# A change to a kernel

A Trainium2 kernel in raw Bass. Each change is traced through the code before it is run; then its result is given, and at the end why.

## The inputs

From the reference program:

~~~python
D_MODEL = 1024
BATCH = 1
SEQ = 1024
DEPTH = 2
DEC_BATCH = 8
DEC_SEQ = 1
PAST_LEN = 1024
PAGE_SIZE = 128
N_EVEN = (DEPTH + 1) // 2
N_ODD = DEPTH // 2
EPS = 1e-6
DN_HEADS = 4
DN_DK = 128
DN_DV = 128
DN_CONV = 4
DN_CHUNK = 64
SW_HEADS = 8
SW_KV_HEADS = 2
SW_GROUP = SW_HEADS // SW_KV_HEADS
SW_HD = 64
WINDOW = 128
GLA_HEADS = 4
GLA_DK = 128
GLA_DV = 256
GLA_RANK = 16
GLA_TAU = 16.0
GLA_CHUNK = 64
D_FF = 4 * D_MODEL
DN_QK = DN_HEADS * DN_DK
DN_V = DN_HEADS * DN_DV
DN_CONV_CH = 2 * DN_QK + DN_V
SW_Q = SW_HEADS * SW_HD
SW_KV = SW_KV_HEADS * SW_HD
EVEN_IN = DN_CONV_CH + DN_V + 2 * DN_HEADS + SW_Q + 2 * SW_KV
EVEN_MIX = DN_V + SW_Q
GLA_QK = GLA_HEADS * GLA_DK
GLA_V = GLA_HEADS * GLA_DV
ODD_IN = 2 * GLA_QK + 2 * GLA_V + GLA_RANK
kernel_name = "hybrid_deltanet_swa_gla_step"
_drawn_inputs = setup_inputs
def setup_inputs(seed: int = 0) -> dict:
    key = jax.random.key(seed)
    ks = iter(jax.random.split(key, 32))
    nrm = lambda shape, s: jax.random.normal(next(ks), shape, jnp.float32) * s
    return {
        "x_prompt": nrm((BATCH, SEQ, D_MODEL), 1.0),
        "x_sample": nrm((DEC_BATCH, DEC_SEQ, D_MODEL), 1.0),
        "state_dn": nrm((N_EVEN, DEC_BATCH, DN_HEADS, DN_DK, DN_DV), 0.1),
        "state_dn_conv": nrm((N_EVEN, DEC_BATCH, DN_CONV - 1, DN_CONV_CH), 1.0),
        "cache_swa_k": nrm((N_EVEN, DEC_BATCH, WINDOW, SW_KV_HEADS, SW_HD), 1.0),
        "cache_swa_v": nrm((N_EVEN, DEC_BATCH, WINDOW, SW_KV_HEADS, SW_HD), 1.0),
        "state_gla": nrm((N_ODD, DEC_BATCH, GLA_HEADS, GLA_DK, GLA_DV), 0.3),
        "norm_mix": 1.0 + nrm((DEPTH, D_MODEL), 0.02),
        "norm_mlp": 1.0 + nrm((DEPTH, D_MODEL), 0.02),
        "norm_final": 1.0 + nrm((D_MODEL,), 0.02),
        "even_w_in": nrm((N_EVEN, D_MODEL, EVEN_IN), D_MODEL ** -0.5),
        "dn_conv_w": nrm((N_EVEN, DN_CONV, DN_CONV_CH), DN_CONV ** -0.5),
        "dn_a_log": jnp.log(jax.random.uniform(next(ks), (N_EVEN, DN_HEADS), jnp.float32, 1.0, 16.0)),
        "dn_dt_bias": nrm((N_EVEN, DN_HEADS), 0.1),
        "dn_norm": 1.0 + nrm((N_EVEN, DN_DV), 0.02),
        "sw_sinks": nrm((N_EVEN, SW_HEADS), 0.5),
        "even_w_out": nrm((N_EVEN, EVEN_MIX, D_MODEL), EVEN_MIX ** -0.5),
        "gla_w_in": nrm((N_ODD, D_MODEL, ODD_IN), D_MODEL ** -0.5),
        "gla_w_gate_up": nrm((N_ODD, GLA_RANK, GLA_QK), GLA_RANK ** -0.5),
        "gla_b_gate": nrm((N_ODD, GLA_QK), 0.1),
        "gla_norm": 1.0 + nrm((N_ODD, GLA_DV), 0.02),
        "gla_w_out": nrm((N_ODD, GLA_V, D_MODEL), GLA_V ** -0.5),
        "mlp_w_up": nrm((DEPTH, D_MODEL, D_FF), D_MODEL ** -0.5),
        "mlp_w_down": nrm((DEPTH, D_FF, D_MODEL), D_FF ** -0.5),
    }
def setup_inputs(seed=0):
    import zlib
    import numpy as np
    out = dict(_drawn_inputs(seed))
    spreads = {}
    factors = {'norm_final': 8.147,
     'dn_norm': 5.963,
     'sw_sinks': 5.642,
     'gla_norm': 26.822,
     'norm_mlp': 2.699}
    for name, (base, spread) in spreads.items():
        noise = np.random.default_rng([zlib.crc32(name.encode()), seed]).standard_normal(out[name].shape)
        drawn = base * np.exp(spread * noise) if base else spread * noise
        out[name] = __import__('jax').numpy.asarray(drawn.astype(out[name].dtype))
    for name, factor in factors.items():
        out[name] = (out[name] * factor).astype(out[name].dtype)
    return out
~~~

## The kernel

This version passes the check below. Parts that the changes do not touch are left out, as marked.

~~~python
import concourse.bass as bass
from concourse import mybir
from contextlib import ExitStack
from dataclasses import dataclass
F32 = mybir.dt.float32
F32R = mybir.dt.float32r
U32 = mybir.dt.uint32
ALU = mybir.AluOpType
ACT = mybir.ActivationFunctionType
AX = mybir.AxisListType
P = 128
D = 1024
# ... lines 13 to 17 left out
HEADS = 4
# ... lines 19 to 29 left out
GDV = 256
# ... lines 31 to 71 left out
    def at(self, turn, name):
        return turn * len(self.names) + self.place[name]
# ... lines 74 to 107 left out
def make_plan(c):
# ... lines 109 to 124 left out
    def projection(half, layer, norm):
        c.first["proj", layer, half.name] = n["g"]
        if layer == 0:
            for slot, t0 in ((T_Q, 0), (T_K, 4), (T_V, 8)):
                for t in range(4):
                    tile(half, 0, "conv", t0 + t, cols_view(even, (t0 + t) * P), slot=slot + t, norm=norm,
# ... lines 131 to 195 left out
    c.before = {}
# ... lines 197 to 204 left out
def make(nc, es, ins, outs):
# ... lines 206 to 208 left out
    def at(name, shape, offset, dt=F32):
        return nc.alloc_sbuf_tensor_at(name, shape, dt, offset=offset)
# ... lines 211 to 214 left out
    c.at, c.sem = at, sem
    c.counted = {}
    def marks(name, names):
        if name not in c.counted:
            c.counted[name] = Marks(sem(name), names)
        return c.counted[name]
    c.marks = marks
# ... lines 222 to 235 left out
    c.gates = take("gate_consts", [8, 4])
# ... lines 237 to 255 left out
    c.ps = es.enter_context(nc.psum_tensor("ps", [P, 8, 512], F32))
# ... lines 257 to 282 left out
    bank = 2 * ((tile.g if g is None else g) % 2)
# ... lines 284 to 292 left out
    at, owed = -1, 0
# ... lines 294 to 317 left out
def setup_buffers(c):
    at = c.slot_at["b"](0)
    c.rows = c.at("prompt_rows", [P, NB, D], at)
# ... lines 321 to 326 left out
    (c.consts, c.turned, c.placed, c.gated) = map(c.sem, ("consts", "rows_turned", "rows_placed", "gates_made"))
def setup_sync(c, sp):
# ... lines 329 to 350 left out
    sp.dma_start(c.gates[0:4, 1:2], ins["dn_dt_bias"].rearrange("e h -> h e")).then_inc(c.gates_in, 16)
    sp.dma_start(c.gates[0:4, 2:3], ins["dn_a_log"].rearrange("e h -> h e")).then_inc(c.gates_in, 16)
    sp.dma_start(c.sinks[:], ins["sw_sinks"].rearrange("e h -> (e h)").partition_broadcast(P)).then_inc(c.gates_in, 16)
SETUP_CONSTS = 7
def setup_gpsimd(c, pool):
# ... lines 356 to 359 left out
    g.memset(c.gates[:], -1.0).then_inc(c.consts, 1)
    pool.wait_ge(c.consts, 4)
    g.memset(c.gates[0:4, 0:1], 1.0).then_inc(c.consts, 1)
    g.memset(c.gates[:, 1:2], 0.0).then_inc(c.consts, 1)
# ... lines 364 to 390 left out
def setup_tensor(c, pe):
# ... lines 392 to 394 left out
    c.nc.tensor.transpose(c.ps[:, 3, 0:V_ROWS], c.vrows[:], c.ident[0:V_ROWS, 0:V_ROWS]).then_inc(c.turned, 1)
    turn_rows(c, pe, 1)
def turn_rows(c, pe, k):
# ... lines 398 to 401 left out
        last = c.nc.tensor.transpose(c.ps[:, 4 + k % 4, b * P:(b + 1) * P], c.rows[:, b, k * P:(k + 1) * P], c.ident[:])
    last.then_inc(c.turned, 1)
# ... lines 404 to 408 left out
def setup_vector(c, dve):
    place_rows(c, dve, 0)
    dve.wait_ge(c.turned, 2)
    c.nc.vector.tensor_copy(c.vcols[:, 0:V_ROWS], c.ps[:, 3, 0:V_ROWS]).then_inc(c.placed, 1)
    split_lower(c, dve, c.nc.vector, c.tiles[0])
def place_rows(c, dve, k):
    dve.wait_ge(c.turned, k + 2 if k else 1)
# ... lines 416 to 485 left out
        bank, slot = 2 * (g % 2), g % 2
# ... lines 487 to 522 left out
        last = c.nc.tensor.matmul(c.ps[:, 2 * ((g + 1) % 2) + i, 0:half.width], c.ones[:], sums_buffer(c, norm)[:, half.cols(i)],
                                  start=True, stop=True)
# ... lines 525 to 527 left out
    bank = 2 * ((g + 1) % 2)
# ... lines 529 to 779 left out
        self.T = c.marks("late_turned", "x0 x1 x2 x3 x4 x5 x6 x7 s b")
        self.S = c.marks("late_placed", "x0 x1 x2 x3 x4 x5 x6 x7 s b")
        self.paces = [3] * 10
    def tensor(self, pe):
        c, t, S = self.c, self.c.nc.tensor, self.S
# ... lines 785 to 808 left out
        c, a, T = self.c, self.c.nc.scalar.activation, self.T
# ... lines 810 to 828 left out
class Turn:
    def __init__(self, marks, turn):
        self.marks, self.turn = marks, turn
    def __call__(self, name):
        return self.marks.done(self.turn, name)
    def at(self, name):
        return self.marks.sem, self.marks.at(self.turn, name)
class DeltaGates(Phase):
    def __init__(self, c, half, area, need):
        self.c, self.half, self.need = c, half, need
        n = half.n
        self.y, self.t1, self.mask = area("gate_in", [8, n]), area("gate_tmp", [8, n]), area("chunk_mask", [8, n])
        self.sq, self.r = area("unit_squares", [P, HEADS, n]), area("unit_factor", [P, n])
        turn = half.index
        self.T = Turn(c.marks("unit_by_tensor", "sum0 " + " ".join(f"wide{i}" for i in range(HEADS)) + " sum1 "
                              + " ".join(f"wide{i + HEADS}" for i in range(HEADS))), turn)
        self.S = Turn(c.marks("gate_by_scalar", "exp ln l0 e0 l1 e1"), turn)
        self.V = Turn(c.marks("gate_by_vector", "y low soft decay sum " + " ".join(f"u{i}" for i in range(8))), turn)
        self.G = Turn(c.marks("gate_by_gpsimd", "mask0 mask1 " + " ".join(f"s{i}" for i in range(8))), turn)
# ... lines 848 to 856 left out
        rows = self.c.proj[self.half.name][:, T_AB, :]
# ... lines 858 to 882 left out
    def tensor(self, pe):
# ... lines 884 to 888 left out
        for group in range(2):
# ... lines 890 to 902 left out
            for turn in range(half.pieces):
                pe.wait_ge(*self.S.at(f"e{group}"))
                for i in self.round(group, turn):
# ... lines 906 to 912 left out
                    last.then_inc(*self.T(f"wide{i}"))
# ... lines 914 to 920 left out
        c, half, bank = self.c, self.half, self.bank(i)
        return c.ps[:, bank, 0:half.width] if half.pieces == 1 else c.ps[:, bank:bank + 2, 0:half.width]
    def scalar(self, act):
# ... lines 924 to 926 left out
        else:
            act.wait_ge(c.gates_in, 48)
            a(c.gates[0:4, 2:3], c.gates[0:4, 2:3], ACT.Exp).then_inc(c.gated, 1)
        yield
        act.wait_ge(*self.V.at("low"))
        a(self.t1[:], self.t1[:], ACT.Exp).then_inc(*self.S("exp"))
        act.wait_ge(*self.S.at("exp"))
        a(self.t1[:], self.t1[:], ACT.Ln, bias=c.ones[0:8, 0:1]).then_inc(*self.S("ln"))
# ... lines 935 to 949 left out
    def vector(self, dve):
        c, v, half = self.c, self.c.nc.vector, self.half
        rows = c.proj[half.name][:, T_AB, :]
        y, t1, gs = self.y, self.t1, c.gates
# ... lines 954 to 963 left out
        v.scalar_tensor_tensor(out=t1[:], in0=y[:], scalar=-1.0, in1=y[:], op0=ALU.mult, op1=ALU.min
# ... lines 965 to 968 left out
        v.scalar_tensor_tensor(out=y[:], in0=y[:], scalar=0.0, in1=t1[:], op0=ALU.max, op1=ALU.add
# ... lines 970 to 977 left out
        for group in range(2):
            for turn in range(half.pieces):
                for i in self.round(group, turn):
                    dve.wait_ge(*self.T.at(f"wide{i}"))
# ... lines 982 to 1006 left out
class Delta(Phase):
    def __init__(self, c, half, area):
# ... lines 1009 to 1022 left out
        self.T = c.marks("delta_by_tensor", "cols g beta kn vn qk kk " + " ".join(f"x{n} y{n}" for n in levels)
                         + " ks v o d")
        self.S = c.marks("delta_by_scalar", "cols ecols egb bb dec rest " + " ".join(f"x{n}" for n in range(1, TOP))
                         + " x5 diagonal x6 v o")
        self.V = c.marks("delta_by_vector", "beg diff el rest att decb mt blocks part0 t0 n0 kdc vb "
                         + " ".join(f"inv{n}" for n in range(1, TOP)) + " first0 first1 t5 t6 past left s")
# ... lines 1029 to 1041 left out
    def gpsimd(self, pool):
        c, g, half = self.c, self.c.nc.gpsimd, self.half
        T, S, V = self.T, self.S, self.V
# ... lines 1045 to 1051 left out
        for b in half.blocks:
            did = Turn(self.G, b)
# ... lines 1054 to 1069 left out
    def tensor(self, pe):
        c, t, half = self.c, self.c.nc.tensor, self.half
        S, V, G = self.S, self.V, self.G
        proj = c.proj[half.name]
        A, B, C, E = (heads(c.ps[:, n, :]) for n in range(4, 8))
        rows = proj[:, T_AB, :]
# ... lines 1076 to 1081 left out
        for b in half.blocks:
            tok, did = half.tokens(b), Turn(self.T, b)
# ... lines 1084 to 1131 left out
        c, t, V = self.c, self.c.nc.tensor, self.V
# ... lines 1133 to 1177 left out
    def scalar(self, act):
        c, a, half = self.c, self.c.nc.scalar.activation, self.half
        T, V = self.T, self.V
        A, B, C, E = (heads(c.ps[:, n, :]) for n in range(4, 8))
        c.delta_gates[half.name].over(act)
        for b in half.blocks:
            tok, did = half.tokens(b), Turn(self.S, b)
# ... lines 1185 to 1223 left out
    def vector(self, dve):
        c, v, half = self.c, self.c.nc.vector, self.half
        T, S, G = self.T, self.S, self.G
# ... lines 1227 to 1239 left out
        for b in half.blocks:
            did, at = Turn(self.V, b), self.V
# ... lines 1242 to 1260 left out
            v.tensor_tensor(self.mt[:], A, self.dec[:], ALU.mult).then_inc(*did("mt"))
            dve.wait_ge(at.sem, at.at(b, "mt"))
            for blk in BLOCKS:
                last = v.tensor_copy(self.md[blk], self.mt[blk, :, blk])
            last.then_inc(*did("blocks"))
            yield
            dve.wait_ge(at.sem, at.at(b, "blocks"))
            v.tensor_tensor(self.xs[:], self.md[:], c.block_masks[:, 0].unsqueeze(1).to_broadcast(flat), ALU.mult
                            ).then_inc(*did("part0"))
            dve.wait_ge(at.sem, at.at(b, "part0"))
            v.tensor_tensor(self.tb[:, 1], self.xs[:], c.block_eye[:].unsqueeze(1).to_broadcast(flat), ALU.add
                            ).then_inc(*did("t0"))
            dve.wait_ge(at.sem, at.at(b, "t0"))
            v.transpose(self.tb[:, 0].rearrange("p h n -> p (h n)"), self.tb[:, 1].rearrange("p h n -> p (h n)")
                        ).then_inc(*did("n0"))
            dve.wait_ge(T.sem, T.at(b, "kn"))
            dve.wait_ge(S.sem, S.at(b, "rest"))
            v.tensor_tensor(self.kdc[:], C, per_head(self.rest[:]), ALU.mult).then_inc(*did("kdc"))
            yield
            for level in range(1, LEVELS):
                Y = self.banks(c, level)[1]
                by_block = Y[:, 0:2 * HEADS * BLK].rearrange("p (a h n) -> p a h n", a=2, h=HEADS)
                if level == 1:
                    dve.wait_ge(T.sem, T.at(b, "vn"))
                    v.tensor_tensor(self.vb[:], E, per_head(self.ecols[:, HEADS:2 * HEADS]), ALU.mult).then_inc(*did("vb"))
                yield
                if level == TOP:
                    dve.wait_ge(at.sem, at.at(b, f"inv{level - 1}"))
                    for blk in BLOCKS[0:2]:
                        last = v.tensor_copy(self.tn[blk, :, blk], self.tb[blk, 0])
                    last.then_inc(*did("first0"))
                dve.wait_ge(T.sem, T.at(b, f"y{level}"))
                if level < TOP:
                    dve.wait_ge(at.sem, at.at(b, f"inv{level - 1}" if level > 1 else "n0"))
                    v.tensor_tensor(self.tb[:], self.tb[:], by_block, ALU.add).then_inc(*did(f"inv{level}"))
                elif level == TOP:
                    first, second = BLOCKS[0:2]
                    v.tensor_copy(self.tn[second, :, first], by_block[second, 0]).then_inc(*did("first1"))
                    for early, late in runs(level):
                        last = v.tensor_copy(self.tt[early, :, late], by_block[early, 1])
                    last.then_inc(*did("t5"))
                else:
                    early, late = runs(level)[0]
                    v.tensor_copy(self.tt[early, :, late], Y[early, 0:HEADS * RUN].rearrange("p (h n) -> p h n", h=HEADS)
                                  ).then_inc(*did("t6"))
                yield
            dve.wait_ge(T.sem, T.at(b, "ks"))
            dve.wait_ge(at.sem, at.at(b, "vb"))
            v.tensor_tensor(self.past[:], A, per_head(self.beg[:]), ALU.mult).then_inc(*did("past"))
            dve.wait_ge(at.sem, at.at(b, "past"))
            v.tensor_tensor(self.vb[:], self.vb[:], self.past[:], ALU.subtract).then_inc(*did("left"))
            yield
            yield
            dve.wait_ge(T.sem, T.at(b, "d"))
            if b:
                dve.wait_ge(at.sem, at.at(b - 1, "s"))
            for h in range(HEADS):
                last = v.scalar_tensor_tensor(out=self.state[:, h], in0=self.state[:, h], scalar=self.el[:, h:h + 1],
                                              in1=E[:, h], op0=ALU.mult, op1=ALU.add)
            last.then_inc(*did("s"))
            yield
    def sync(self, sp):
        c = self.c
        if self.half is SECOND:
            for _ in range(len(self.paces) - 1):
                yield
            sp.wait_ge(self.V.sem, self.V.end(NB - 1))
            sp.dma_start(c.outs["p_state_dn"].rearrange("e b h k v -> k (e b h) v"), self.state[:]
                         ).then_inc(c.delta_stored, 16)
            yield
class DeltaSamples(Phase):
    def __init__(self, c, area):
        self.c, self.need = c, 0
        U = DEC * HEADS
        self.states = area("states", [P, U, P])
        self.ee, self.dots = area("gates", [P, 8, DEC]), area("qk_dots", [P, HEADS, DEC])
        self.both = area("products", [P, DEC, HEADS, 2])
        self.prod, self.tmp = (area(n, [P, HEADS, DEC]) for n in ("qk", "tmp"))
        self.own = area("own_columns", [P, DEC, HEADS, BLK])
        self.v_cols, self.v_rows, self.gathered = area("v_cols", [P, HEADS, BLK]), area("v_rows", [P, P]), area("gathered", [P, P])
# ... lines 1341 to 1347 stand in the diff
        self.loaded, self.stored, self.tail_stored = c.sem("ds_loaded"), c.sem("ds_stored"), c.sem("ds_tail_stored")
        self.paces = [4] * (5 + DEC)
    def over(self, eng):
        eng.wait_ge(*self.T.at("wide7"))
        eng.wait_ge(*self.S.at("decay7"))
        eng.wait_ge(*self.V.at("new7"))
    def sync(self, sp):
        c = self.c
        c.delta["b"].over(sp)
        sp.dma_start(self.states[:], c.ins["state_dn"].rearrange("e b h k v -> k (e b h) v")).then_inc(self.loaded, 16)
        old = c.ins["state_dn_conv"].rearrange("e b i c -> (e b) i c")
        conv_out = c.outs["s_state_dn_conv"].rearrange("e b i c -> (e b) i c")
        sp.dma_start(conv_out[:, 0:HALO - 1, :], old[:, 1:HALO, :]).then_inc(self.tail_stored, 16)
        yield
        yield
        yield
        sp.wait_ge(*self.S.at("t2"))
        sp.dma_start(c.outs["p_state_dn_conv"].rearrange("e b i c -> (e b i) c"),
                     self.tails[0:HALO].rearrange("p t n -> p (t n)")).then_inc(self.tail_stored, 16)
        sp.dma_start(conv_out[:, HALO - 1, :], self.tails[HALO:].rearrange("p t n -> p (t n)")
                     ).then_inc(self.tail_stored, 16)
        yield
        yield
        for b in range(DEC):
            sp.wait_ge(*self.V.at(f"new{b}"))
            sp.dma_start(c.outs["s_state_dn"].rearrange("e b h k v -> k (e b) h v")[:, b],
                         self.states[:, b * HEADS:(b + 1) * HEADS, :]).then_inc(self.stored, 16)
            yield
    def tensor(self, pe):
        c, t = self.c, self.c.nc.tensor
        proj = c.proj["b"]
        past = slice(SECOND.prompt, SECOND.n)
        c.delta["b"].over(pe)
        for r in range(8):
            one = c.ident[0:8, r:r + 1].to_broadcast([8, P])
            last = t.matmul(c.ps[:, 4, r * DEC:(r + 1) * DEC], one, proj[0:8, T_AB, past], start=True, stop=True)
        last.then_inc(*self.T("gates"))
        yield
        pe.wait_ge(*self.V.at("prod"))
        pe.wait_ge(*self.S.at("gates"))
        t.matmul(c.ps[:, 4, 64:64 + HEADS * DEC], c.ones[:], self.prod[:], start=True, stop=True).then_inc(*self.T("dots"))
        pe.wait_ge(c.halo_kept, 13 + 24)
        for g3 in range(3):
            for n in range(4):
                last = t.transpose(c.ps[0:HALO + DEC, 5 + g3, n * P:(n + 1) * P], c.tail[:, 4 * g3 + n, :], c.ident[:])
            last.then_inc(*self.T(f"t{g3}"))
        yield
        pe.wait_ge(self.loaded, 16)
        pe.wait_ge(*self.V.at("dots"))
        for b in range(DEC):
            for h, blk in enumerate(BLOCKS):
                last = t.matmul(c.ps[blk, 4, P:2 * P], self.own[:, b, h], self.states[:, b * HEADS + h], start=b == 0,
                                stop=b == DEC - 1)
        last.then_inc(*self.T("mult"))
        yield
        pe.wait_ge(*self.S.at("gathered"))
        t.transpose(c.ps[:, 4, 2 * P:3 * P], self.gathered[:], c.ident[:]).then_inc(*self.T("turned"))
        yield
        pe.wait_ge(*self.V.at("vnew"))
        t.transpose(c.ps[:, 4, 3 * P:4 * P], self.v_cols[:].rearrange("p h n -> p (h n)"), c.ident[:]
                    ).then_inc(*self.T("rows"))
        yield
        pe.wait_ge(*self.S.at("rows"))
        for b in range(DEC):
            if b >= 2:
# ... lines 1413 to 1427 stand in the diff
        act.wait_ge(*self.T.at("gates"))
        a(self.ee[:], c.ps[:, 4, 0:64], ACT.Exp).then_inc(*self.S("gates"))
        yield
        for g3 in range(3):
            act.wait_ge(*self.T.at(f"t{g3}"))
            a(self.tails[:, 4 * g3:4 * g3 + 4], c.ps[0:HALO + DEC, 5 + g3, :], ACT.Copy).then_inc(*self.S(f"t{g3}"))
        yield
        act.wait_ge(*self.T.at("mult"))
        a(self.gathered[:], c.ps[:, 4, P:2 * P], ACT.Copy).then_inc(*self.S("gathered"))
        yield
        yield
        act.wait_ge(*self.T.at("rows"))
        a(self.v_rows[:], c.ps[:, 4, 3 * P:4 * P], ACT.Copy).then_inc(*self.S("rows"))
        yield
        act.wait_ge(*self.S.at("gates"))
        for b in range(DEC):
            for h in range(HEADS):
                u = b * HEADS + h
                last = a(self.states[:, u], self.states[:, u], ACT.Copy, scale=self.ee[:, h, b:b + 1])
            last.then_inc(*self.S(f"decay{b}"))
            yield
    def vector(self, dve):
        c, v = self.c, self.c.nc.vector
        proj = c.proj["b"]
        past = slice(SECOND.prompt, SECOND.n)
        q, k, x = (proj[:, s:s + HEADS, past] for s in (T_Q, T_K, T_V))
        eg, beta = self.ee[:, 0:HEADS], self.ee[:, HEADS:2 * HEADS]
        by_head = self.both[:].rearrange("p b h n -> p n h b")
        did = self.V
        c.delta["b"].over(dve)
        v.memset(self.own[:], 0.0)
        v.memset(self.v_cols[:], 0.0).then_inc(*did("zero"))
        v.tensor_tensor(self.prod[:], q, k, ALU.mult).then_inc(*did("prod"))
        dve.wait_ge(*did.at("zero"))
        for b in range(DEC):
            both = proj[:, T_Q:T_K + HEADS, SECOND.prompt + b].rearrange("p (n h) -> p n h", h=HEADS)[:, 0:3:2]
            last = v.tensor_copy(self.own[:, b, :, b:b + DEC + 1:DEC].rearrange("p h n -> p n h"), both)
        last.then_inc(*did("own"))
        yield
        dve.wait_ge(*self.T.at("dots"))
        v.tensor_copy(self.dots[:], c.ps[:, 4, 64:64 + HEADS * DEC].rearrange("p (h b) -> p h b", h=HEADS)
                      ).then_inc(*did("dots"))
        yield
        yield
        dve.wait_ge(*self.T.at("turned"))
        turned = c.ps[:, 4, 2 * P:3 * P].rearrange("p (h c) -> p h c", h=HEADS)[:, :, 0:2 * DEC]
        v.tensor_copy(by_head, turned.rearrange("p h (n b) -> p n h b", n=2)).then_inc(*did("both"))
        dve.wait_ge(*self.S.at("gates"))
        dve.wait_ge(*did.at("both"))
        v.tensor_tensor(self.tmp[:], by_head[:, 1], eg, ALU.mult).then_inc(*did("e"))
        dve.wait_ge(*did.at("e"))
        v.tensor_tensor(self.vnew, x, self.tmp[:], ALU.subtract).then_inc(*did("v"))
        dve.wait_ge(*did.at("v"))
        v.tensor_tensor(self.vnew, self.vnew, beta, ALU.mult).then_inc(*did("vnew"))
        v.tensor_tensor(self.tmp[:], by_head[:, 0], eg, ALU.mult).then_inc(*did("eq"))
        dve.wait_ge(*did.at("eq"))
        v.tensor_tensor(self.prod[:], self.vnew, self.dots[:], ALU.mult).then_inc(*did("dv"))
        dve.wait_ge(*did.at("dv"))
        v.tensor_tensor(q, self.tmp[:], self.prod[:], ALU.add).then_inc(*did("o"))
        yield
        yield
        for b in range(DEC):
            dve.wait_ge(*self.T.at(f"wide{b}"))
            dve.wait_ge(*self.S.at(f"decay{b}"))
            for h in range(HEADS):
                u = b * HEADS + h
                last = v.scalar_tensor_tensor(out=self.states[:, u], in0=self.wide(b, h),
                                              scalar=k[:, h, b:b + 1], in1=self.states[:, u], op0=ALU.mult, op1=ALU.add)
            last.then_inc(*did(f"new{b}"))
            yield
W2 = 2 * P
class Window(Phase):
    def __init__(self, c, half, area, need):
        self.c, self.half, self.need = c, half, need
        self.kx, self.vn = c.window_keys, c.window_values
        self.rel = area("distance", [P, W2])
        self.sc = [area(f"scores{i}", [P, SWH, W2]) for i in range(2)]
        self.pt = [area(f"probs{i}", [P, SWH // 2, 2, P]) for i in range(2)]
        self.mx, self.nm, self.sums, self.es, self.rd = (area(n, [P, SWH]) for n in (
            "max", "minus_max", "sums", "sink_exp", "rden"))
        self.kr = area("k_rows", [P, P]) if half is SECOND else None
        self.T = c.marks("window_by_tensor", "sc0 sc2 sc1 sc3 vt")
        self.T2 = c.marks("window_turned_by_tensor", "tr0 tr1 tr2 tr3 o")
        self.S = c.marks("window_by_scalar", "k0 k1 k2 exp0 exp1 es")
        self.S2 = c.marks("window_taken_by_scalar", "p0 p1 p2 p3 o")
        self.V = c.marks("window_by_vector", "b0 b2 b1 b3 max mx nm es vn sums rd sc0 sc1")
# ... lines 1514 to 1537 left out
    def gpsimd(self, pool):
        c, g, turn = self.c, self.c.nc.gpsimd, self.half.index
        did = Turn(self.G, turn)
# ... lines 1541 to 1558 left out
        T, T2, S, S2, V = self.T, self.T2, self.S, self.S2, self.V
# ... lines 1560 to 1612 left out
        last = half.blocks[-1]
# ... lines 1614 to 1625 left out
    def scalar(self, act):
        c, a, half = self.c, self.c.nc.scalar.activation, self.half
        T, T2, V = self.T, self.T2, self.V
# ... lines 1629 to 1642 left out
        for b, past in self.turns():
            tok, slot, did, sc = half.tokens(b), b % 2, Turn(self.S, b), self.sc[b % 2]
# ... lines 1645 to 1678 left out
    def vector(self, dve):
        c, v, half = self.c, self.c.nc.vector, self.half
        T, T2, S = self.T, self.T2, self.S
# ... lines 1682 to 1685 left out
        for b, past in self.turns():
            slot, did, at, sc = b % 2, Turn(self.V, b), self.V, self.sc[b % 2]
            lo = P if b == 0 else 0
            yield
            dve.wait_ge(*Turn(self.G, half.index).at("early"))
# ... lines 1691 to 1734 left out
        c, V = self.c, self.V
# ... lines 1736 to 1745 left out
class WindowSamples(Phase):
    def __init__(self, c, area):
# ... lines 1748 to 1757 left out
        self.T = Turn(c.marks("ws_by_tensor", "new k0 k1 scores probs o"), 0)
        self.S = Turn(c.marks("ws_by_scalar", "new own k0 k1 exp es pt"), 0)
        self.V = Turn(c.marks("ws_by_vector", "q0 q1 q2 q3 b0 b1 s0 s1 max mx es sub sums add rd sc o0 o1 o2 o3"), 0)
        self.G = Turn(c.marks("ws_by_gpsimd", "rel zero own " + " ".join(f"slope{i}" for i in range(J * G))), 0)
# ... lines 1762 to 1770 left out
    def sync(self, sp):
# ... lines 1772 to 1779 left out
        for name in ("cache_swa_k", "cache_swa_v"):
            old, new = (a.rearrange("e b w g d -> (e b) (w g d)") for a in (c.ins[name], c.outs["s_" + name]))
            sp.dma_start(new[:, 0:P * P - P].rearrange("b (x y) -> x b y", x=16),
                         old[:, P:P * P].rearrange("b (x y) -> x b y", x=16)).then_inc(self.stored, 16)
        sp.wait_ge(*self.S.at("new"))
# ... lines 1785 to 1807 left out
    def tensor(self, pe):
# ... lines 1809 to 1813 left out
        last.then_inc(*self.T("new"))
# ... lines 1815 to 1846 left out
    def scalar(self, act):
# ... lines 1848 to 1850 left out
        act.wait_ge(*self.T.at("new"))
        a(self.news[:], c.ps[0:DEC, 4, 0:2 * P].rearrange("p (n d) -> p n d", n=2), ACT.Copy).then_inc(*self.S("new"))
# ... lines 1853 to 1908 left out
        v.tensor_tensor(sums[:], sums[:], es[:], ALU.add).then_inc(*did("add"))
# ... lines 1910 to 2069 left out
class GlaGates(Phase):
    def __init__(self, c, half, logs, area, need):
# ... lines 2072 to 2074 left out
        self.y, self.t1, self.mask = area("gate", [P, 2, n]), area("gate_exp", [P, 2, n]), area("chunk_mask", [P, n])
        hs = range(HEADS)
        turn = half.index
        self.T = Turn(c.marks("gg_by_tensor", " ".join(f"p{h}" for h in hs)), turn)
        self.S = Turn(c.marks("gg_by_scalar", " ".join(f"e{h} l{h}" for h in hs)), turn)
        self.V = Turn(c.marks("gg_by_vector", "y0 low0 y1 low1 min0 sum0 y2 low2 min1 sum1 y3 low3 min2 sum2 min3 sum3"),
                      turn)
        self.G = Turn(c.marks("gg_by_gpsimd", "mask0 mask1"), turn)
# ... lines 2083 to 2105 left out
        rows = self.c.proj[self.half.name][:, G_D, :]
# ... lines 2107 to 2134 left out
    def scalar(self, act):
# ... lines 2136 to 2138 left out
        for h in range(HEADS):
            e = self.t1[:, h % 2]
# ... lines 2141 to 2145 left out
    def vector(self, dve):
# ... lines 2147 to 2150 left out
        def start(h):
            yy, e = self.y[:, h % 2], self.t1[:, h % 2]
# ... lines 2153 to 2162 left out
        def end(h):
            yy, e = self.y[:, h % 2], self.t1[:, h % 2]
# ... lines 2165 to 2177 left out
class Gla(Phase):
    def __init__(self, c, half, logs, area):
# ... lines 2180 to 2188 left out
        self.T = c.marks("gla_by_tensor", "v0 v1 diag " + " ".join(f"p{n}" for n in lv) + " kt o d")
        self.S = c.marks("gla_by_scalar", "eg vn0 vn1 " + " ".join(f"e{n}" for n in range(LEVELS + 1)) + " kdn o0 o1")
        self.V = c.marks("gla_by_vector", "diag qeg e0 l0 " + " ".join(f"e{n} l{n} sel{n - 1}" for n in lv[1:])
                         + f" blocks kd sel{LEVELS - 1} s")
        self.G = c.marks("gla_by_gpsimd", " ".join(f"e{n} l{n}" for n in lv) + " left")
# ... lines 2194 to 2203 left out
    def gpsimd(self, pool):
        g, half, V = self.c.nc.gpsimd, self.half, self.V
        self.before(pool)
        for b in half.blocks:
            did = Turn(self.G, b)
# ... lines 2209 to 2226 left out
    def scalar(self, act):
        c, a, half = self.c, self.c.nc.scalar.activation, self.half
        T, V, G = self.T, self.V, self.G
        proj = c.proj[half.name]
        self.before(act)
        for b in half.blocks:
            tok, did = half.tokens(b), Turn(self.S, b)
# ... lines 2234 to 2252 left out
    def tensor(self, pe):
        c, t, half = self.c, self.c.nc.tensor, self.half
        S, V = self.S, self.V
        proj = c.proj[half.name]
        self.before(pe)
        for b in half.blocks:
            tok, did = half.tokens(b), Turn(self.T, b)
# ... lines 2260 to 2307 left out
            for h in range(HEADS):
                last = t.matmul(c.ps[:, 6 + h // 2, (h % 2) * GDV:(h % 2 + 1) * GDV], self.kdn[:, h],
                                self.vn[:, 2 * h:2 * h + 2], start=True, stop=True)
            last.then_inc(*did("d"))
            yield
    def vector(self, dve):
        c, v, half = self.c, self.c.nc.vector, self.half
        T, S = self.T, self.S
        proj = c.proj[half.name]
        self.before(dve)
        if half is FIRST:
            v.memset(self.state[:], 0.0).then_inc(c.gla_zeroed, 1)
        v.memset(self.att[:], 0.0).then_inc(self.cleared, 1)
        for b in half.blocks:
            tok, did, at = half.tokens(b), Turn(self.V, b), self.V
            q, k = proj[:, G_Q:G_Q + HEADS, tok], proj[:, G_K:G_K + HEADS, tok]
            dve.wait_ge(T.sem, T.at(b, "diag"))
            v.tensor_tensor(self.att_blocks[:], heads(c.ps[:, 6, 0:HEADS * BLK]),
                            c.block_eye[:].unsqueeze(1).to_broadcast([P, HEADS, BLK]), ALU.mult).then_inc(*did("diag"))
            dve.wait_ge(S.sem, S.at(b, "eg"))
            v.tensor_tensor(self.qeg[:], q, self.eg[:], ALU.mult).then_inc(*did("qeg"))
            yield
            def factors(level):
                w_e, w_l = early_late(self.w[level % 2][:], level)
                d_e, d_l = early_late(self.d[level % 2][:], level)
                dve.wait_ge(S.sem, S.at(b, f"e{level}"))
                if level >= 2:
                    dve.wait_ge(T.sem, T.at(b, f"p{level - 2}"))
                v.tensor_tensor(w_e, early_late(k, level)[0], d_e, ALU.mult).then_inc(*did(f"e{level}"))
                v.tensor_tensor(w_l, early_late(q, level)[1], d_l, ALU.mult).then_inc(*did(f"l{level}"))
            def select(level):
                dve.wait_ge(T.sem, T.at(b, f"p{level}"))
                dve.wait_ge(at.sem, at.at(b, f"sel{level - 1}" if level else "diag"))
                if level >= TOP:
                    dve.wait_ge(self.cleared, 1)
                    for early, late in runs(level):
                        last = v.tensor_copy(self.att[early, :, late], heads(c.ps[:, 7 - level % 2, :])[early, :, late])
                    last.then_inc(*did(f"sel{level}"))
                    return
                _, late = early_late(self.att_blocks[:], level)
                where = early_late_of(c.block_masks[:, level].bitcast(U32), level)[1]
                v.copy_predicated(late, where.unsqueeze(1).to_broadcast([P, HEADS, BLK // 2 ** (level + 1), 2 ** level]),
                                  joined(heads(c.ps[:, 7 - level % 2, 0:2 * BLK]), level)).then_inc(*did(f"sel{level}"))
            factors(0)
            yield
            for level in range(1, LEVELS):
                factors(level)
                select(level - 1)
                yield
            for blk in BLOCKS:
                last = v.tensor_copy(self.att[blk, :, blk], self.att_blocks[blk])
            last.then_inc(*did("blocks"))
            dve.wait_ge(S.sem, S.at(b, f"e{LEVELS}"))
            v.tensor_tensor(self.kd[:], k, self.d[LEVELS % 2][:], ALU.mult).then_inc(*did("kd"))
            select(LEVELS - 1)
            yield
            yield
            dve.wait_ge(T.sem, T.at(b, "d"))
            if b:
                dve.wait_ge(at.sem, at.at(b - 1, "s"))
            else:
                dve.wait_ge(c.gla_zeroed, 1)
            for h in range(HEADS):
                last = v.scalar_tensor_tensor(out=self.state[:, h], in0=self.state[:, h], scalar=self.eg[:, h, P - 1:P],
                                              in1=c.ps[:, 6 + h // 2, (h % 2) * GDV:(h % 2 + 1) * GDV],
                                              op0=ALU.mult, op1=ALU.add)
            last.then_inc(*did("s"))
            yield
    def sync(self, sp):
        c = self.c
        if self.half is SECOND:
            for _ in range(len(self.paces) - 1):
                yield
            sp.wait_ge(self.V.sem, self.V.end(NB - 1))
            sp.dma_start(c.outs["p_state_gla"].rearrange("o b h k v -> k (o b h) v"), self.state[:]
                         ).then_inc(c.gla_stored, 16)
            yield
class GlaSamples(Phase):
    def __init__(self, c, logs, area):
        self.c, self.need, self.logs = c, 0, logs
        self.states = area("states", [P, 2, 2 * HEADS, GDV])
        self.own = area("own_columns", [P, DEC, HEADS, BLK])
        self.v_cols, self.v_rows, self.gathered = (area("v_cols", [P, 2, HEADS, BLK]), area("v_rows", [P, 2, P]),
                                                   area("gathered", [P, 2, P]))
# ... lines 2392 to 2398 stand in the diff
        self.loaded = [c.sem(f"gs_loaded{i}") for i in range(2)]
        self.stored = [c.sem(f"gs_stored{i}") for i in range(2)]
        self.paces = [6] * (4 + DEC)
    def over(self, eng):
        eng.wait_ge(*self.T.at("turned"))
        eng.wait_ge(*self.S.at("gathered"))
        eng.wait_ge(*self.V.at("o"))
    def unit(self, b, h):
        return self.states[:, b // 2 % 2, (b % 2) * HEADS + h]
    def sync(self, sp):
        c = self.c
        c.gla["b"].over(sp)
        old = c.ins["state_gla"].rearrange("o b h k v -> k (o b) h v")
        new = c.outs["s_state_gla"].rearrange("o b h k v -> k (o b) h v")
        def load(part):
            for b in (2 * part, 2 * part + 1):
                sp.dma_start(self.states[:, part % 2, (b % 2) * HEADS:(b % 2 + 1) * HEADS], old[:, b]
                             ).then_inc(self.loaded[part % 2], 16)
        load(0)
        load(1)
        yield
        yield
        for b in range(DEC):
            part = b // 2
            if b % 2 and 1 <= part < DEC // 2 - 1:
                sp.wait_ge(self.stored[(part - 1) % 2], 32 * ((part - 1) // 2 + 1))
                load(part + 1)
            sp.wait_ge(*self.V.at(f"new{b}"))
            sp.dma_start(new[:, b], self.states[:, part % 2, (b % 2) * HEADS:(b % 2 + 1) * HEADS]
                         ).then_inc(self.stored[part % 2], 16)
            yield
    def tensor(self, pe):
        c, t = self.c, self.c.nc.tensor
        c.gla["b"].over(pe)
        pe.wait_ge(*self.V.at("prod"))
        t.matmul(c.ps[:, 5, 0:HEADS * DEC], c.ones[:], self.prod[:], start=True, stop=True).then_inc(*self.T("dots"))
        pe.wait_ge(*self.V.at("v"))
        for j in range(2):
            last = t.transpose(c.ps[:, 6, j * P:(j + 1) * P], self.v_cols[:, j].rearrange("p h n -> p (h n)"), c.ident[:])
        last.then_inc(*self.T("rows"))
        yield
        pe.wait_ge(*self.V.at("own"))
        pe.wait_ge(*self.V.at("dots"))
        pe.wait_ge(*self.S.at("rows"))
        yield
        for b in range(DEC):
            part = b // 2
            if b % 2 == 0:
                pe.wait_ge(self.loaded[part % 2], 32 * (part // 2 + 1))
                for b2 in (b, b + 1):
                    for h, blk in enumerate(BLOCKS):
# ... lines 2450 to 2465 stand in the diff
        for j in range(2):
            last = t.transpose(c.ps[:, 4, GDV + j * P:GDV + (j + 1) * P], self.gathered[:, j], c.ident[:])
# ... lines 2468 to 2475 stand in the diff
        a(self.eg[:], self.logs[:, :, SECOND.prompt:], ACT.Exp, scale=1.0 / TAU).then_inc(*self.S("eg"))
        yield
        act.wait_ge(*self.T.at("rows"))
        a(self.v_rows[:], c.ps[:, 6, 0:GDV].rearrange("p (j n) -> p j n", j=2), ACT.Copy).then_inc(*self.S("rows"))
        yield
        act.wait_ge(*self.S.at("eg"))
        for b in range(DEC):
            act.wait_ge(*self.T.at(f"m{b // 2}"))
            for h in range(HEADS):
                last = a(self.unit(b, h), self.unit(b, h), ACT.Copy, scale=self.eg[:, h, b:b + 1])
            last.then_inc(*self.S(f"decay{b}"))
            yield
        a(self.gathered[:], c.ps[:, 4, 0:GDV].rearrange("p (j n) -> p j n", j=2), ACT.Copy).then_inc(*self.S("gathered"))
        yield
    def vector(self, dve):
        c, v = self.c, self.c.nc.vector
        proj, past, did = c.proj["b"], slice(SECOND.prompt, SECOND.n), self.V
        q, k, x = (proj[:, s:s + n, past] for s, n in ((G_Q, HEADS), (G_K, HEADS), (G_V, 2 * HEADS)))
        c.gla["b"].over(dve)
        v.memset(self.own[:], 0.0)
        v.memset(self.v_cols[:], 0.0).then_inc(*did("zero"))
        dve.wait_ge(*did.at("zero"))
        v.tensor_copy(self.v_cols[:, :, :, 0:DEC].rearrange("p j h b -> p h j b"), x.rearrange("p (h j) b -> p h j b", j=2)
                      ).then_inc(*did("v"))
        v.tensor_tensor(self.prod[:], q, k, ALU.mult).then_inc(*did("prod"))
        dve.wait_ge(*self.S.at("eg"))
        v.tensor_tensor(self.qe[:], q, self.eg[:], ALU.mult).then_inc(*did("qe"))
        dve.wait_ge(*did.at("qe"))
        for b in range(DEC):
            last = v.tensor_copy(self.own[:, b, :, b], self.qe[:, :, b])
        last.then_inc(*did("own"))
        yield
        dve.wait_ge(*self.T.at("dots"))
        v.tensor_copy(self.dots[:], c.ps[:, 5, 0:HEADS * DEC].rearrange("p (h b) -> p h b", h=HEADS)
                      ).then_inc(*did("dots"))
        dve.wait_ge(*did.at("dots"))
        v.tensor_tensor(self.dv[:], x.rearrange("p (h a) b -> p h a b", a=2),
                        self.dots[:].unsqueeze(2).to_broadcast([P, HEADS, 2, DEC]), ALU.mult).then_inc(*did("dv"))
        yield
        for b in range(DEC):
            dve.wait_ge(*self.T.at(f"wide{b}"))
            dve.wait_ge(*self.S.at(f"decay{b}"))
            for h in range(HEADS):
                last = v.scalar_tensor_tensor(out=self.unit(b, h), in0=self.wide(b, h),
                                              scalar=k[:, h, b:b + 1], in1=self.unit(b, h), op0=ALU.mult, op1=ALU.add)
            last.then_inc(*did(f"new{b}"))
            yield
        yield
        dve.wait_ge(*did.at("dv"))
        dve.wait_ge(*self.T.at("turned"))
        turned = c.ps[:, 4, GDV:2 * GDV].rearrange("p (j h c) -> p j h c", j=2, h=HEADS)[:, :, :, 0:DEC]
        v.tensor_tensor(x.rearrange("p (h a) b -> p h a b", a=2), self.dv[:], turned.rearrange("p a h b -> p h a b"), ALU.add
                        ).then_inc(*did("o"))
        yield
class SecondResidual(Phase):
    opens = "odd_b"
    def __init__(self, c):
        self.c, self.need, self.paces = c, 0, [0]
    def sync(self, sp):
        c = self.c
        c.finish[1, "b"].over(sp)
        sp.wait_ge(c.gla_stored, 16)
        sp.wait_ge(c.x_stored, 64)
        sp.dma_start(c.x2[:], c.x_store["b"]).then_inc(c.x_back, 16)
        yield
class Final(Phase):
    def __init__(self, c, half, x, area, need):
        self.c, self.half, self.x, self.need = c, half, x, need
        self.norm = c.final[half.name]
        self.scale = area("scale", [P, half.n])
        self.y, self.rows = area("y", [P, 2, KT, P]), area("rows", [P, 2, D])
        self.parts = [(b, P) for b in half.blocks]
        self.T = c.marks("y_by_tensor", "t0 t1")
        self.S = c.marks("y_by_scalar", "r0 r1")
        self.V = c.marks("y_by_vector", "y")
        self.stored = [c.sem(f"y_stored{i}") for i in range(2)]
        self.paces = [6] * (len(self.parts) + 2)
    def over(self, eng):
        b = self.half.blocks[-1]
        eng.wait_ge(self.T.sem, self.T.end(b))
# ... lines 2556 to 2605 left out
class FinalTail(Phase):
    def __init__(self, c, x, area):
# ... lines 2608 to 2610 left out
        self.rows, self.own = area("rows", [P, self.nb, D]), area("own", [P, SECOND.n])
        self.sample_rows = area("sample_rows", [DEC, D])
        self.scale = area("row_scale", [P, self.nb + 1])
        self.T = Turn(c.marks("tail_by_tensor", "sums block0 block1 block2 samples left3 right3"), 0)
        self.S = Turn(c.marks("tail_by_scalar", "log exp row1 left3"), 0)
        self.V = Turn(c.marks("tail_by_vector", " ".join(f"y{t}" for t in range(KT)) + " total row0 row2 samples right3"), 0)
# ... lines 2617 to 2623 left out
        rows, bank = (P, self.bank(b)) if b < self.nb else (DEC, self.bank(0))
# ... lines 2625 to 2663 left out
        last = c.tiles[-1]
# ... lines 2665 to 2730 left out
def make_phases(c):
# ... lines 2732 to 2735 left out
    c.gla_state = c.at("gla_state", [P, HEADS, GDV], s0)
# ... lines 2737 to 2749 left out
        at = first["proj", 0, n]
# ... lines 2751 to 2756 left out
        through = [(a_at(T_K), a_at(T_V + HEADS))] if half is FIRST else []
# ... lines 2758 to 2765 left out
    def odd(half, more):
        n = half.name
        at = first["proj", 1, n]
        places = area(f"gla_{n}", 4096, more)
        logs = places("logs", [P, HEADS, half.n])
        c.gla_gates[n] = GlaGates(c, half, logs, places.passing("gates"), at + 1)
# ... lines 2772 to 2824 left out
OUTPUTS = [("y_prompt", (1, SEQ, D)), ("y_sample", (DEC, 1, D)), ("p_state_dn", (1, 1, HEADS, P, P)),
           ("p_state_dn_conv", (1, 1, CONV - 1, 3 * HEADS * P)), ("p_cache_swa_k", (1, 1, P, KVH, HD)),
           ("p_cache_swa_v", (1, 1, P, KVH, HD)), ("p_state_gla", (1, 1, HEADS, P, GDV)),
           ("s_state_dn", (1, DEC, HEADS, P, P)), ("s_state_dn_conv", (1, DEC, CONV - 1, 3 * HEADS * P)),
           ("s_cache_swa_k", (1, DEC, P, KVH, HD)), ("s_cache_swa_v", (1, DEC, P, KVH, HD)),
           ("s_state_gla", (1, DEC, HEADS, P, GDV))]
def kernel(**inputs):
# ... lines 2832 to 2836 left out
    ins = {name: nc.dram_tensor(name, a.shape, mybir.dt.from_np(a.dtype), kind="ExternalInput").ap()
           for name, a in arrays.items()}
    outs = {name: nc.dram_tensor("o_" + name, shape, F32, kind="ExternalOutput").ap() for name, shape in OUTPUTS}
# ... lines 2840 to 2842 left out
~~~

## The check

Each version is built for the chip and then run in the instruction-level simulator with its race detector on. The run must end, and the outputs must be finite and agree with the reference within bounds. A version can fail by a data race, a semaphore race, a deadlock, NaN or inf, wrong values, a read of memory that it has not written, or a refusal by the build. The simulator fills memory that was never written with NaN and refuses most reads of bytes that still belong to an earlier tile.

## Change 1, to the kernel above

~~~diff
--- before.py
+++ after.py
@@ -1341,7 +1341,7 @@
         self.vnew = self.v_cols[:, :, 0:DEC]
         self.tails = area("tails", [HALO + DEC, 12, P])
         bs = range(DEC)
-        self.T = Turn(c.marks("ds_by_tensor", "gates dots t0 t1 t2 mult turned rows " + " ".join(f"pair{b} wide{b}" for b in bs)), 0)
+        self.T = Turn(c.marks("ds_by_tensor", "gates dots t0 t1 t2 mult turned rows " + " ".join(f"wide{b}" for b in bs)), 0)
         self.S = Turn(c.marks("ds_by_scalar", "gates t0 t1 t2 gathered rows " + " ".join(f"decay{b}" for b in bs)), 0)
         self.V = Turn(c.marks("ds_by_vector", "zero prod own dots both e v vnew eq dv o "
                               + " ".join(f"new{b}" for b in bs)), 0)
@@ -1413,15 +1413,12 @@
                 pe.wait_ge(*self.V.at(f"new{b - 2}"))
             for h, blk in enumerate(BLOCKS):
                 part, row = slice(blk.start, blk.start + DEC), blk.start + b
-                if h == 2:
-                    last.then_inc(*self.T(f"pair{b}"))
-                    pe.wait_ge(*self.T.at(f"pair{b}"))
                 last = t.matmul(self.wide(b, h), c.ident[part, row:row + 1].to_broadcast([DEC, P]), self.v_rows[part],
                                 start=True, stop=True)
             last.then_inc(*self.T(f"wide{b}"))
             yield
     def wide(self, b, h):
-        return self.c.ps[:, 4 + 2 * (b % 2) + h % 2, h // 2 * P:(h // 2 + 1) * P]
+        return self.c.ps[:, 4 + h, b % 2 * P:(b % 2 + 1) * P]
     def scalar(self, act):
         c, a = self.c, self.c.nc.scalar.activation
         c.delta["b"].over(act)
@@ -2392,7 +2389,7 @@
         self.eg, self.qe, self.prod, self.dots = (area(n, [P, HEADS, DEC]) for n in ("decay", "q_decayed", "qk", "dots"))
         self.dv = area("dots_v", [P, HEADS, 2, DEC])
         bs = range(DEC)
-        self.T = Turn(c.marks("gs_by_tensor", "dots rows " + " ".join("m%d " % (b // 2) * (b % 2 == 0) + f"head{b} wide{b}"
+        self.T = Turn(c.marks("gs_by_tensor", "dots rows " + " ".join("m%d " % (b // 2) * (b % 2 == 0) + f"wide{b}"
                                                                       for b in bs) + " turned"), 0)
         self.S = Turn(c.marks("gs_by_scalar", "eg rows " + " ".join(f"decay{b}" for b in bs) + " gathered"), 0)
         self.V = Turn(c.marks("gs_by_vector", "zero v prod qe own dots dv " + " ".join(f"new{b}" for b in bs) + " o"), 0)
@@ -2450,16 +2447,12 @@
                         last = t.matmul(c.ps[blk, 4, 0:GDV], self.own[:, b2, h], self.unit(b2, h), start=b2 == 0,
                                         stop=b2 == DEC - 1)
                 last.then_inc(*self.T(f"m{part}"))
-            if b:
-                pe.wait_ge(*self.V.at(f"new{b - 1}"))
+            if b >= 2:
+                pe.wait_ge(*self.V.at(f"new{b - 2}"))
             for h, blk in enumerate(BLOCKS):
                 part, row = slice(blk.start, blk.start + DEC), blk.start + b
-                if h == 3:
-                    pe.wait_ge(*self.T.at(f"head{b}"))
                 last = t.matmul(self.wide(b, h), c.ident[part, row:row + 1].to_broadcast([DEC, P]),
                                 self.v_rows[part].rearrange("p j n -> p (j n)"), start=True, stop=True)
-                if h == 0:
-                    last.then_inc(*self.T(f"head{b}"))
             last.then_inc(*self.T(f"wide{b}"))
             yield
         pe.wait_ge(*self.S.at("gathered"))
@@ -2468,8 +2461,7 @@
         last.then_inc(*self.T("turned"))
         yield
     def wide(self, b, h):
-        n = b * HEADS + h
-        return self.c.ps[:, 5 + n % 3, n // 3 % 2 * GDV:(n // 3 % 2 + 1) * GDV]
+        return self.c.ps[:, (5, 6, 7, 1)[h], b % 2 * GDV:(b % 2 + 1) * GDV]
     def scalar(self, act):
         c, a = self.c, self.c.nc.scalar.activation
         c.gla["b"].over(act)
~~~

### Trace

1. The hunks in order.
- Hunk 1: `ds_by_tensor` loses its eight `pair{b}` marks, so `wide0..wide7` follow `rows` directly.
- Hunk 2: `DeltaSamples.tensor` loses the increment and wait on `pair{b}` before h == 2. `wide(b, h)` moves from bank `4 + 2 * (b % 2) + h % 2`, columns `h // 2 * P`, to bank `4 + h`, columns `b % 2 * P`.
- Hunk 3: `gs_by_tensor` loses `head{b}`.
- Hunk 4: `GlaSamples.tensor` loses the `head{b}` increment and wait. The wait on `new{b - 1}` for b >= 1 becomes one on `new{b - 2}` for b >= 2.
- Hunk 5: the GLA `wide` becomes bank `(5, 6, 7, 1)[h]`, columns `b % 2 * GDV`.

2. Marks first. Is every removed name also unused, and does each remaining count match its increments? The delta list is now gates, dots, t0, t1, t2, mult, turned, rows, wide0..wide7. The printed tensor code increments them in that order, one each. No printed line still uses `pair`. In GLA the list is dots, rows, m0, wide0, wide1, m1, wide2 and so on up to wide7, turned. The loop increments `m{part}` on even b and then `wide{b}`, which is the same order. The `over` waits name `wide7`, `turned`, `decay7`, `new7`, `gathered` and `o`, all of which still exist. The semaphore arithmetic closes.

3. Row tiles in delta. Each matmul takes K = 8 rows starting at `blk.start`, which gives four different row tiles (0, 32, 64, 96) for the four heads. The Trainium skill's PSUM page says that writes from different row tiles into one bank × quadrant collide. The old map put h = 0 and h = 2 in the same bank, and `pair{b}` separated them. With the new map, b = 0 sends h = 0, 1, 2, 3 to banks 4, 5, 6, 7. At b = 1 the banks are again 4, 5, 6, 7 with the same row tile in each. Within one bank only one row tile ever writes, so the removed `pair` wait is not needed for this purpose.

4. Earlier users of banks 4 to 7 in delta. Before b = 0, `pe.wait_ge(*self.S.at("rows"))` covers ScalarE's reads of tails in banks 5, 6, 7 and of the rows in bank 4, because `t0 t1 t2 gathered rows` is its order. VectorE's read of `turned` in bank 4 precedes `vnew`, which PE has already awaited. The first trip starts on quiet banks.

5. Now VectorE against PE from one sample to the next. Writer at b = 0: banks 4..7, columns 0:128, then `wide0`. Reader: VectorE waits `wide0` and `decay0`, then four `scalar_tensor_tensor` read `self.wide(0, h)`, that is bank 4 + h, columns 0:128, all partitions, and only the last increments `new0`. PE at b = 1: the condition `if b >= 2` is false, so no wait on VectorE is met. It writes banks 4..7, columns 128:256, all 128 partitions. Does anything order VectorE's b = 0 reads before those writes? Before this loop PE last waited on `S.at("rows")`, and `yield` orders no engine against another. Nothing in the printed loop orders them.

6. Do the disjoint columns save it? The byte ranges 0:128 and 128:256 do not overlap. The bank is the same, though, and so are all four quadrants. The Trainium skill's PSUM page says a TensorE write and a VectorE read in one bank × quadrant collide even at disjoint columns. The old map used banks 4, 5 for even b and 6, 7 for odd b, so the distance of two in `new{b - 2}` was enough there. The new map reuses each bank on every b while the wait distance remains two.

7. A middle trip, b = 4: PE waits `new2` and writes banks 4..7, columns 0:128. VectorE may be reading b = 3 from columns 128:256 of banks 4..7, and `new3` is not awaited. The last trip, b = 7, waits `new5` while b = 6 may be under read. Each trip from b = 1 to b = 7 has the same gap. As for byte reuse, b and b + 2 share columns and the wait on `new{b - 2}` covers that.

8. Does the surrounding code show that bank sharing matters, rather than bytes alone? In `DeltaSamples.tensor` the `dots` matmul writes bank 4, columns 64:96, and reads `prod`. It still waits `S.at("gates")`, whose ScalarE read covers columns 0:64. No operand or byte of the matmul needs that wait; it keeps the two engines apart on the bank. The new `wide` loop lacks the corresponding wait.

9. Could timing hide it? VectorE's b = 0 reads also need `decay0`, four ScalarE copies issued after `S.at("gates")`. PE's b = 1 matmuls need no later event. Interleaved projection matmuls may stretch PE's spacing, but an unforced distance is not an order.

10. GLA, same questions. Row tiles: banks 5, 6, 7, 1 hold one head each, so dropping `head{b}` is sound. The output is 256 fp32 columns at 0 or 256, within a 512-column bank. VectorE reading b = 0 from columns 0:256 of those banks is unordered with PE's b = 1 writes to columns 256:512, since the wait on `new0` no longer stands before b = 1. The old `new{b - 1}` wait stopped that. This is a second instance of the fault.

11. Bank 1 in GLA. Projections use `bank = 2 * (... % 2)` and, for a half with two pieces, the bank after it, so bank 1 is theirs for such a half. Which half's projections are interleaved with `GlaSamples` stands in left-out lines. Whether bank 1 is free is not decided here, and the finding does not need it. The `m{part}` groups stay alone in bank 4 until `gathered`, which is unaffected.

12. Weighing. Values would be right by byte ranges, the marks are consistent and no cycle of waits appears. The fault met first is in `DeltaSamples`: PE's `wide1` writes in banks 4..7 against VectorE's reads of `wide(0, h)`, with no wait between them. The GLA loop repeats it later. The forecast is a report of a PSUM bank conflict as a data race.

Verdict before the run: it fails with a data race (chance of passing: 8 in 100).

### Result

The version failed with a data race.

~~~text
PsumBankConflict: PSUM bank conflict (core 0): DVE READ(ps) and the earlier PE WRITE(ps) both use PSUM bank 4, partitions 0-31, and nothing orders them: the earlier instruction is PE instruction #5108 and engine DVE is only synchronized with PE instructions through #5095.
Prior Instruction I-15018 :  PE Matmult out=[dt.float32@ps_set+2176:[[4096, 128], [1, 128]]] in=[dt.float32@ds_v_rows_158_set:[[128, 8], [1, 128]], dt.float32@ident_49_set+1:[[128, 8], [0, 128]]] start_tensor_calc=True stop_tensor_calc=True tile_size=(32, 128) tile_position=(0, 0) 
Current Instruction I-6507 : DVE TensorScalarPtr wait:S[ds_by_scalar]>=7 out=[dt.float32@ds_states_150_set:[[4096, 128], [1, 128]]] in=[dt.float32@ps_set+2048:[[4096, 128], [1, 128]], dt.float32@proj_b_75_set+4672:[[13000, 128], [1, 1]], dt.float32@ds_states_150_set:[[4096, 128], [1, 128]]] op0=AluOpType.mult reverse0=False op1=AluOpType.add reverse1=False apply_transpose=False is_tensor_scalar_addr=False is_scalar_tensor_tensor=True is_tensor_tensor_scan=False negate_second_output=False 
~~~

## Trying a fix

Step 5 found it: PE #5108 writes `wide(1, 0)` at `ps` 2176 (bank 4, column 128); I-6507, waiting `ds_by_scalar` >= 7 (`decay0`), reads `wide(0, 0)` at 2048. PE needs `new{b - 1}` before reusing these banks; step 10 names the GLA copy.

~~~diff
--- before.py
+++ after.py
@@ -1410,6 +1410,6 @@
         pe.wait_ge(*self.S.at("rows"))
         for b in range(DEC):
-            if b >= 2:
-                pe.wait_ge(*self.V.at(f"new{b - 2}"))
+            if b:
+                pe.wait_ge(*self.V.at(f"new{b - 1}"))
             for h, blk in enumerate(BLOCKS):
                 part, row = slice(blk.start, blk.start + DEC), blk.start + b
@@ -2448,6 +2448,6 @@
                                         stop=b2 == DEC - 1)
                 last.then_inc(*self.T(f"m{part}"))
-            if b >= 2:
-                pe.wait_ge(*self.V.at(f"new{b - 2}"))
+            if b:
+                pe.wait_ge(*self.V.at(f"new{b - 1}"))
             for h, blk in enumerate(BLOCKS):
                 part, row = slice(blk.start, blk.start + DEC), blk.start + b
~~~

Each trip now starts after VectorE's last read of the previous one, in both loops, while each head keeps its own bank and `pair` and `head` stay removed. `new{b - 1}` needs only `wide{b - 1}` and `decay{b - 1}`, so no cycle appears and no count changes. The remaining risk is bank 1 in GLA: a two-piece projection beside `GlaSamples` would use it too. The interleaved half likely has one piece, but that rests on left-out lines. Chance of passing: 82 in 100.

The patched version passed the check.

The run confirms both `new{b - 1}` waits together, neither alone; the patched version was not run on a chip. The waits cure the fault and give up the PE-VectorE overlap of adjacent samples in `DeltaSamples`; in GLA the patch restores the wait that the change had loosened. In the forecast, "Each trip now starts after" is false for GLA: on even b the `m{part}` matmuls precede the wait. The one-piece half was a guess at left-out lines.

## Why change 1 failed

The deciding rule, on the Trainium skill's PSUM page and in the message, is that accesses by two engines to one bank × quadrant need ordering, disjoint columns included. Before the change, `4 + 2 * (b % 2) + h % 2` kept adjacent delta samples in disjoint bank pairs, so distance two sufficed; in GLA the wait on `new{b - 1}` did the work. A chip would be exposed too: the page measured `PSUM_COLLISION` and wrong read data for overlapping accesses. How often this kernel would overlap was not run.

The trace in hindsight. The trace's forecast was right. Steps 5 and 6 decided it and hold: no wait on VectorE before b = 1, and disjoint columns of one bank do not help. The message confirms that pair, at h = 0.

Step 10's second fault in GLA is not in the message; the patched version mends it in the same run, so no run showed it alone. Step 11 left bank 1 open because of left-out lines. The patched version still uses `(5, 6, 7, 1)[h]` and passed, which settles it for the simulator; on a chip it was not run. Step 9's remark on interleaved projections also leaned on unseen lines, but carried no weight.

To carry over. When a PSUM double buffer is remapped from alternating banks to alternating columns of one bank, and both turns use the same quadrants, check that each write is ordered after the other engine's read of the immediately preceding turn; a wait two turns back protects the bytes but not the bank.
